# A change to a kernel

A Trainium2 kernel in Tile. Each change is traced through the code before it is run; then its result is given, and at the end why.

## The inputs

From the reference program:

~~~python
D_MODEL = 2048
BATCH = 1
SEQ = 256
DEPTH = 1
CTX_LEN = 256
GRID_W = 64
N_DIR = 2
MIX_WIDTH = D_MODEL
GLA_HEADS = 4
GLA_WIDTH = MIX_WIDTH // 2
GLA_DV = GLA_WIDTH // GLA_HEADS
GLA_DK = GLA_DV // 2
GLA_LR = 16
GLA_NORMALIZER = 16.0
MLSTM_HEADS = 4
MLSTM_WIDTH = MIX_WIDTH - GLA_WIDTH
MLSTM_DV = MLSTM_WIDTH // MLSTM_HEADS
MLSTM_DK = MLSTM_DV // 2
CHUNK = 64
D_FF = 128 * ((8 * D_MODEL // 3 + 127) // 128)
CONV_K = 3
EPS = 1e-6
PROJ_SIZES = (GLA_HEADS * GLA_DK, GLA_HEADS * GLA_DK, GLA_WIDTH, GLA_WIDTH, GLA_LR,
              MLSTM_HEADS * MLSTM_DK, MLSTM_HEADS * MLSTM_DK, MLSTM_WIDTH, MLSTM_WIDTH,
              N_DIR * 2 * MLSTM_HEADS)
PROJ_WIDTH = sum(PROJ_SIZES)
PROJ_SPLITS = tuple(int(s) for s in np.cumsum(PROJ_SIZES)[:-1])
DEPTH_2 = 2
PLE_DIM = 256
POOL_EXPAND = 2
E_POOL = POOL_EXPAND * D_MODEL
POOL_WINDOWS = (2, 4, 8, 16)
N_POOL_GROUPS = len(POOL_WINDOWS)
G_POOL = E_POOL // N_POOL_GROUPS
N_HEADS = D_MODEL // 128
V_DIM = 128
def setup_inputs(seed=0):
    out = dict(first_inputs(seed))
    for name, value in second_inputs(seed + 1).items():
        if name != "x":
            out[name + "_2"] = value
    return out
def setup_inputs(seed=0):
    import zlib
    import numpy as np
    out = dict(_drawn_inputs(seed))
    spreads = {}
    factors = {'mlstm_g_norm': 3.092,
     'conv_b': 8.0,
     'post_norm_2': 2.855,
     'pool_scale_2': 3.519,
     'mla_q_norm_2': 6.518,
     'mla_kv_norm_2': 4.033,
     'ple_norm_2': 23.098}
    for name, (base, spread) in spreads.items():
        noise = np.random.default_rng([zlib.crc32(name.encode()), seed]).standard_normal(out[name].shape)
        drawn = base * np.exp(spread * noise) if base else spread * noise
        out[name] = __import__('jax').numpy.asarray(drawn.astype(out[name].dtype))
    for name, factor in factors.items():
        out[name] = (out[name] * factor).astype(out[name].dtype)
    return out
~~~

## The kernel

This version passes the check below. Parts that the changes do not touch are left out, as marked.

~~~python
import contextlib
import numpy as np
import concourse.bass as bass
import concourse.mybir as mybir
F32 = mybir.dt.float32
F32R = mybir.dt.float32r
I32 = mybir.dt.int32
AF = mybir.ActivationFunctionType
ALU = mybir.AluOpType
AX = mybir.AxisListType
PSUM = bass.MemoryType.PSUM
P = 128
D = 2048
T = 256
EPS = 1e-6
DFF = 5504
NFC = DFF // P
EPOOL = 4096
WINDOWS = (2, 4, 8, 16)
BIG = 1e30
OUTG = ((0, 512), (512, 512), (1024, 512), (1536, 256), (1792, 256))
NG = len(OUTG)
MODS = {"inputs": 1.0, "keys": 1.0, "values": 1.25, "gates": 0.75, "output": 0.5, "ffn": 0.15}
SIDE = {"keys": 1.0, "queries": 1.0, "values": 1.4, "gates": 1.6, "attention": 1.3}
AHEAD = 1000
URGENT = 1500
_CONST_COLS = {}
# ... lines 28 to 32 left out
    def put(name, a):
        nonlocal col
        a = np.asarray(a, np.float32)
        _CONST_COLS[name] = (col, col + a.shape[1])
        parts.append(a)
        col += a.shape[1]
# ... lines 39 to 52 left out
def _level_masks():
    i = np.arange(P)[:, None]
    j = np.arange(P)[None, :]
    m = [(i // (2 * s) == j // (2 * s)) & (i // s != j // s) for s in (1 << n for n in range(7))]
    return np.ascontiguousarray(np.concatenate(m, axis=1), dtype=np.float32)
CONSTS = _consts()
MASKS = _level_masks()
NCONST = CONSTS.shape[1]
class Stream:
    def __init__(self):
        self.gen, self.rate, self.due = None, 0.0, 0.0
    def set(self, gen, rate):
        self.drain()
        self.gen, self.rate, self.due = gen, rate, 0.0
    def step(self):
        if self.gen is not None and next(self.gen, None) is None:
            self.gen = None
        return self.gen is not None
    def tick(self):
        self.due += self.rate
        while self.due >= 1:
            self.due -= 1
            self.step()
    def drain(self):
        while self.step():
            pass
class Kern:
    def __init__(self, tc, a, dbg=None, stop=99):
        self.tc, self.nc, self.a = tc, tc.nc, a
        self.dbg = dbg or {}
        self.stop = stop
        self.uid = 0
        self.mods, self.side = Stream(), Stream()
        self.nacc, self.five = 0, False
    def nm(self, s="t"):
        self.uid += 1
        return f"{s}_{self.uid}"
    def b8(self, shape=(P, 2048), dt=F32):
        return self.pool.tile(list(shape), dt, tag="b8", bufs=14, name=self.nm("b8"))
    def t4(self, shape=(P, 1024), dt=F32):
        return self.pool.tile(list(shape), dt, tag="t4", bufs=4, name=self.nm("t4"))
    def t2(self, shape=(P, 512), dt=F32):
        return self.pool.tile(list(shape), dt, tag="t2", bufs=6, name=self.nm("t2"))
    def t1(self, shape=(P, 256), dt=F32):
        return self.pool.tile(list(shape), dt, tag="t1", bufs=6, name=self.nm("t1"))
    def sm(self, shape, dt=F32):
        return self.pool.tile(list(shape), dt, tag="sm", bufs=28, name=self.nm("sm"))
    def one(self, shape, tag):
        return self.pool.tile(list(shape), F32, tag=tag, bufs=1, name=self.nm(tag))
    def keep(self, shape, name, dt=F32):
        return self.pool.tile(list(shape), dt, tag=name, bufs=1, name=name)
    def acc(self):
        self.nacc += 1
        if self.five and self.nacc % 5 == 0:
            return self.psm()
        return self.psum.tile([P, 512], F32, tag="acc", bufs=4, name=self.nm("acc"))
    def ps(self):
        return self.psum.tile([P, 512], F32, tag="ps", bufs=3, name=self.nm("ps"))
    def psm(self):
        return self.psum.tile([P, 512], F32, tag="mod", bufs=1, name=self.nm("mod"))
    def tap(self, name, ap):
        if name in self.dbg:
            self.nc.sync.dma_start(self.dbg[name], ap.bitcast(F32) if ap.dtype == F32R else ap)
    def c(self, name):
        lo, hi = _CONST_COLS[name]
        return self.cst[:, lo:hi]
    def urgent(self, yes=True):
        return self.tc.high_priority(URGENT) if yes else contextlib.nullcontext()
    def load_raw(self, ap3, nk, ncol):
        raw = self.pool.tile([P, 1024], F32, tag="raw", bufs=4, name=self.nm("raw"))
        rv = raw[:, : nk * ncol].rearrange("p (k n) -> p k n", k=nk)
        self.nc.sync.dma_start(rv, ap3)
        return raw, rv
    def load_w(self, ap3, nk, ncol):
        n = nk * ncol
        raw, _ = self.load_raw(ap3, nk, ncol)
        wh, wl = self.split_w(raw, n)
        return (wh[:, :n].rearrange("p (k n) -> p k n", k=nk),
                wl[:, :n].rearrange("p (k n) -> p k n", k=nk))
    def split_w(self, raw, n):
        nc = self.nc
        wh = self.pool.tile([P, 1024], F32R, tag="wh", bufs=4, name=self.nm("wh"))
        wl = self.pool.tile([P, 1024], F32R, tag="wl", bufs=4, name=self.nm("wl"))
        with self.tc.high_priority(AHEAD):
            nc.scalar.copy(wh[:, :n], raw[:, :n])
            nc.vector.tensor_tensor(out=wl[:, :n], in0=raw[:, :n], in1=wh[:, :n].bitcast(F32), op=ALU.subtract)
        return wh, wl
    def units(self, w, c0, ncol, kts, nk=None):
        nk = nk or max(1, 1024 // ncol)
        kts = list(kts)
        for i in range(0, len(kts), nk):
            ks = kts[i:i + nk]
            self.tick()
            src = w[ks[0] * P:(ks[-1] + 1) * P, c0:c0 + ncol].rearrange("(k p) n -> p k n", p=P)
            wh, wl = self.load_w(src, len(ks), ncol)
            yield ks, wh, wl
    def tick(self):
        self.mods.tick()
        self.side.tick()
    def mm3(self, out, lh, ll, rh, rl, first, last):
        mm = self.nc.tensor.matmul
        mm(out, lh, rh, start=first, stop=False)
        mm(out, lh, rl, start=False, stop=False)
        mm(out, ll, rh, start=False, stop=last)
    def a_form(self, accs, xs, units, k_first, k_last, ncol=512, woff=0):
        for ks, wh, wl in units:
            for acc, (xh, xl) in zip(accs, xs):
                for i, kt in enumerate(ks):
                    self.mm3(acc, xh(kt), xl(kt), wh[:, i, woff:woff + ncol], wl[:, i, woff:woff + ncol],
                             kt == k_first, kt == k_last)
    def b_form(self, accs, xh, xl, units, k_first, k_last, offs=None):
        offs = offs or [i * P for i in range(len(accs))]
        for ks, wh, wl in units:
            for acc, o in zip(accs, offs):
                for i, kt in enumerate(ks):
                    self.mm3(acc, wh[:, i, o:o + P], wl[:, i, o:o + P], xh(kt), xl(kt),
                             kt == k_first, kt == k_last)
    def b2_form(self, accs, f, units, k_first, k_last):
        mm = self.nc.tensor.matmul
        for ks, wh, wl in units:
            for j, acc in enumerate(accs):
                o = slice(j * P, (j + 1) * P)
                for i, kt in enumerate(ks):
                    mm(acc, wh[:, i, o], f.both(kt), start=kt == k_first, stop=False)
                    mm(acc[:, :T], wl[:, i, o], f(kt)[0], start=False, stop=kt == k_last)
    def b2_group(self, w, c0, hx, n=4, kts=range(16)):
        accs = [self.acc() for _ in range(n)]
        kts = list(kts)
        self.b2_form(accs, hx, self.units(w, c0, n * P, kts), kts[0], kts[-1])
        return accs
    def join(self, out, acc):
        t = self.t1()
        self.nc.scalar.copy(t, acc[:, T:])
        self.nc.vector.tensor_tensor(out=out, in0=acc[:, :T], in1=t, op=ALU.add)
    def rstd(self, ss, n, cols=1, keep=None):
        nc = self.nc
        ms = self.sm([P, cols]) if keep is None else keep[:, :cols]
        nc.vector.tensor_scalar(out=ms, in0=ss, scalar1=1.0 / n, scalar2=EPS, op0=ALU.mult, op1=ALU.add)
        r = self.sm([P, cols])
        nc.gpsimd.tensor_tensor(out=r, in0=ms, in1=self.mhalf[:, :cols], op=ALU.pow)
        return r
    def sumsq(self, src, n, out):
        junk = self.junk
        for o in range(0, n, 512):
            w = min(512, n - o)
            self.nc.scalar.activation(out=junk[:, :w], in_=src[:, o:o + w], func=AF.Square,
                                      accum_out=out[:, o // 512:o // 512 + 1])
    def row_rstd(self, src, n=D):
        nc = self.nc
        k = n // 512
        part = self.sm([P, 4])
        self.sumsq(src, n, part)
        if k > 1:
            ss = self.sm([P, 1])
            nc.vector.tensor_reduce(out=ss, in_=part[:, :k], axis=AX.X, op=ALU.add)
        else:
            ss = part[:, :1]
        return self.rstd(ss, n)
    def bcast_row(self, ap1d, n=D):
        t = self.b8()[:, :n]
        self.nc.sync.dma_start(t, ap1d.partition_broadcast(P))
        return t
    def store_split(self, src, h, l):
        nc = self.nc
        nc.scalar.copy(h, src)
        nc.vector.tensor_tensor(out=l, in0=src, in1=h.bitcast(F32), op=ALU.subtract)
    def xposed(self, srcs, kts, dst, scale=None, shift=None, rs=None):
        nc = self.nc
        nt = len(srcs)
        for k0 in range(0, len(kts), 2):
            pair = kts[k0:k0 + 2]
            pt = self.ps()
            pv = pt.rearrange("p (k t) -> p k t", k=2)
            for i, kt in enumerate(pair):
                for t in range(nt):
                    nc.tensor.transpose(pv[:, i, t * P:(t + 1) * P], srcs[t](kt), self.ident)
            for i, kt in enumerate(pair):
                h, l = dst(kt)
                v = pv[:, i, :nt * P]
                if shift is not None:
                    tmp = self.t1()[:, :nt * P]
                    if kt % 2:
                        nc.scalar.activation(out=tmp, in_=v, func=AF.Identity, scale=scale(kt), bias=shift(kt))
                    else:
                        nc.vector.tensor_scalar(out=tmp, in0=v, scalar1=scale(kt), scalar2=shift(kt),
                                                op0=ALU.mult, op1=ALU.add)
                    self.store_split(tmp, h, l)
                elif scale is not None:
                    nc.scalar.activation(out=h, in_=v, func=AF.Copy, scale=scale(kt))
                    nc.vector.scalar_tensor_tensor(out=l, in0=v, scalar=scale(kt), in1=h.bitcast(F32),
                                                   op0=ALU.mult, op1=ALU.subtract)
                else:
                    nc.scalar.copy(h, v)
                    nc.vector.tensor_tensor(out=l, in0=v, in1=h.bitcast(F32), op=ALU.subtract)
    def act_pair(self, nkt, dt=F32R):
        ts = [self.b8((P, 4, 2, T), dt) for _ in range((nkt + 3) // 4)]
        def f(kt):
            t = ts[kt // 4]
            return t[:, kt % 4, 0, :], t[:, kt % 4, 1, :]
        f.both = lambda kt: ts[kt // 4][:, kt % 4].rearrange("p x t -> p (x t)")
        return f
    @staticmethod
    def b_ops(f):
        return (lambda kt: f(kt)[0]), (lambda kt: f(kt)[1])
    @staticmethod
    def a_ops(f, tt):
        s = slice(tt * P, (tt + 1) * P)
        return (lambda kt: f(kt)[0][:, s]), (lambda kt: f(kt)[1][:, s])
    def run(self):
        tc, nc = self.tc, self.nc
        with tc.tile_pool(name="main", bufs=1) as self.pool, \
                tc.tile_pool(name="psum", bufs=1, space=PSUM) as self.psum, \
                tc.tile_pool(name="dram", bufs=1, space=bass.MemoryType.DRAM) as self.dram:
            with self.tc.manual_schedule(engines={mybir.EngineType.SP}):
                self.setup()
                self.mix_in()
# ... lines 269 to 283 left out
    def rows_T(self, srcs, dst, col):
        nc = self.nc
        t = self.t1((P, P))
        r = 0
        for ap in srcs:
            n = ap.shape[0]
            nc.scalar.dma_start(t[r:r + n, :], ap)
            r += n
        pt = self.ps()
        nc.tensor.transpose(pt[:, :r], t[:r, :], self.ident[:r, :r])
        nc.vector.tensor_copy(dst[:, col:col + r], pt[:, :r])
    def setup(self):
        nc, a = self.nc, self.a
        cr = self.t1((P, P))
        with self.urgent():
            nc.sync.dma_start(cr[0:16, :], a["c"].rearrange("b (k p) -> (b k) p", p=P))
            nc.scalar.dma_start(cr[16:32, :], a["c_ctx"].rearrange("(k p) -> k p", p=P))
# ... lines 301 to 309 left out
        self.pp = [self.dram.tile([2, P, D], F32, name=f"pp{i}") for i in range(2)]
        self.ple = self.ple_steps()
        nc.scalar.activation(out=cr[0:32, :], in_=cr[0:32, :], func=AF.Silu)
        self.cs = self.keep([P, 64], "cs")
        nc.vector.memset(self.cs, 0.0)
        pt = self.ps()
        nc.tensor.transpose(pt[:, :32], cr[0:32, :], self.ident[:32, :32])
        cv = self.cs[:, 0:32].rearrange("p (k r) -> p k r", r=2)
        nc.vector.tensor_copy(cv[:, :, 0], pt[:, 0:16])
        nc.vector.tensor_copy(cv[:, :, 1], pt[:, 16:32])
# ... lines 320 to 330 left out
    def rows(ap):
        return ap.rearrange("(k p) -> k p", p=P)
    def tokens(self, i, src):
        for half in range(2):
            self.xt[i + half] = self.b8((P, 2, 1024))
            self.nc.sync.dma_start(self.xt[i + half], src[0, :, half * 1024:(half + 1) * 1024].rearrange(
                "(t p) n -> p t n", p=P))
    def setup_later(self):
        nc, a = self.nc, self.a
        rows = self.rows
        self.lev = self.keep([P, 7 * P], "lev", mybir.dt.uint8)
        t = self.t4()
        nc.scalar.dma_start(t[:, :7 * P], a["masks"])
        nc.vector.tensor_copy(self.lev, t[:, :7 * P])
        self.vec2 = self.keep([P, 104], "vec2")
        self.rows_T([rows(a["pool_scale_2"][0]), a["ple_norm_2"].rearrange("l (k p) -> (l k) p", p=P),
                     rows(a["mla_q_norm_2"][0]), rows(a["mla_kv_norm_2"][0]),
                     a["pre_norm_2"].rearrange("l (k p) -> (l k) p", p=P)], self.vec2, 0)
        self.pscale = self.vec2[:, 0:32]
        self.plen = (self.vec2[:, 32:48], self.vec2[:, 48:64])
        self.qn = self.vec2[:, 64:68]
        self.kvn = self.vec2[:, 68:72]
        self.pre = (self.vec2[:, 72:88], self.vec2[:, 88:104])
        self.convw = self.keep([P, 10 * NFC], "convw")
        cw = a["conv_w"][0].rearrange("a b (k p) -> (a b k) p", p=P)
        for r0 in range(0, 9 * NFC, P):
            r1 = min(9 * NFC, r0 + P)
            last = [rows(a["conv_b"][0])] if r1 == 9 * NFC else []
            self.rows_T([cw[r0:r1, :]] + last, self.convw, r0)
        self.convb = self.convw[:, 9 * NFC:]
    def mod_pe(self, c0, n, secs):
        nc, a = self.nc, self.a
        m = n * len(secs)
        pt = self.psm()[:, :m]
        for k0 in range(0, 16, 4):
            wm = self.b8((P, 4, m))
            for i, sec in enumerate(secs):
                src = a["w_mod"][0, k0 * P:(k0 + 4) * P, sec * D + c0:sec * D + c0 + n]
                nc.sync.dma_start(wm[:, :, i * n:(i + 1) * n], src.rearrange("(k p) n -> p k n", p=P))
            ins = None
            for j in range(4):
                k = k0 + j
                with self.tc.issue_after(ins) if ins is not None else contextlib.nullcontext():
                    ins = nc.tensor.matmul(pt[32 * j:32 * j + 32, :], self.cs[:, 2 * k:2 * k + 32], wm[:, j, :],
                                           start=k < 4, stop=k >= 12, tile_position=(0, 32 * j)).ins
            if k0 < 12:
                yield 1
        ev = self.t2()[:, :m]
        nc.scalar.copy(ev, pt)
        for q in range(m // P):
            nc.tensor.transpose(pt[:, q * P:(q + 1) * P], ev[:, q * P:(q + 1) * P], self.ident)
        pv = self.sm([P, 8])[:, :2 * m // P].rearrange("p (k r) -> p k r", r=2)
        nc.vector.tensor_reduce(out=pv, in_=pt.rearrange("p (q j r) -> p q r j", j=4, r=32)[:, :, 0:2, :], axis=AX.X,
                                op=ALU.add)
        nk = n // P
        s = slice(c0 // P, c0 // P + nk)
        wide = lambda v: v[:, s].unsqueeze(2).broadcast_to([P, nk, 2])
        for i, sec in enumerate(secs):
            dst = self.mod[sec][:, s, :]
            nc.vector.tensor_tensor(out=dst, in0=pv[:, i * nk:(i + 1) * nk], in1=wide(self.bm[sec]), op=ALU.add)
            if sec in (1, 4):
                nc.vector.tensor_tensor(out=dst, in0=dst, in1=wide(self.g1 if sec == 1 else self.g2), op=ALU.mult)
        yield 1
    def mod_vec(self, sec, blk):
        nc, a = self.nc, self.a
        c0 = sec * D + blk * 512
        ev = self.one([P, 512], "ev")
        for k0 in range(0, 16, 2):
            src = a["w_mod"][0, k0 * P:(k0 + 2) * P, c0:c0 + 512].rearrange("(k p) n -> p k n", p=P)
            _, rv = self.load_raw(src, 2, 512)
            for i in range(2):
                cc = self.cs[:, 2 * (k0 + i):2 * (k0 + i) + 1]
                if k0 + i == 0:
                    nc.vector.tensor_scalar(out=ev, in0=rv[:, i, :], scalar1=cc, scalar2=None, op0=ALU.mult)
                else:
                    nc.vector.scalar_tensor_tensor(out=ev, in0=rv[:, i, :], scalar=cc, in1=ev,
                                                   op0=ALU.mult, op1=ALU.add)
            if k0 < 14:
                yield 1
        if sec == 2:
            pt = self.ps()
            nc.tensor.matmul(pt[0:1], self.c("one"), ev, start=True, stop=True)
            b, g = self.t2(), self.t2()
# ... lines 414 to 418 left out
        if sec == 5:
            pt = self.ps()
            nc.tensor.matmul(pt, self.c("one").broadcast_to([P, P]), ev, start=True, stop=True)
            if blk % 2 == 0:
                self.gtr.append(self.t4())
            b = self.t2()
            nc.sync.dma_start(b, a["b_mod"][0, c0:c0 + 512].partition_broadcast(P))
            nc.vector.tensor_tensor(out=self.gtr[-1][:, (blk % 2) * 512:(blk % 2 + 1) * 512], in0=pt, in1=b, op=ALU.add)
            yield 1
            return
        pv = self.ps()[:, :8].rearrange("p (k r) -> p k r", r=2)
        for q in range(4):
            nc.tensor.matmul(pv[:, q, :], ev[:, q * P:(q + 1) * P], self.c("one").broadcast_to([P, 2]),
# ... lines 432 to 434 left out
        dst = self.mod[sec][:, s, :]
# ... lines 436 to 439 left out
    def mod_steps(self):
        self.gtr = []
        self.gtd = self.dram.tile([1, D], F32, name="gtd")
        for b in range(16):
            yield from self.mod_vec(2 + b // 4, b % 4)
            self.mods_done = b + 1
    def mix_in(self):
        nc, a = self.nc, self.a
        w = a["w_in"][0]
        def normalise(i):
            part = self.sm([P, 2, 4])
            with self.urgent():
                for tt in range(2):
                    for q in range(4):
                        v = self.xt[i + q // 2][:, tt, q % 2 * 512:(q % 2 + 1) * 512]
                        if tt:
                            nc.vector.scalar_tensor_tensor(out=self.junk2, in0=v, scalar=1.0, in1=v, op0=ALU.mult,
                                                           op1=ALU.mult, accum_out=part[:, tt, q:q + 1])
                        else:
                            self.square_sum(v, part[:, tt, q:q + 1])
                ss = self.sm([P, 2])
                nc.vector.tensor_reduce(out=ss, in_=part, axis=AX.X, op=ALU.add)
                r = self.rstd(ss, D, 2)
                for half, tt in ((0, 0), (0, 1), (1, 0), (1, 1)):
                    t = self.xt[i + half][:, tt, :]
                    nc.vector.tensor_scalar(out=t, in0=t, scalar1=r[:, tt:tt + 1], scalar2=None, op0=ALU.mult)
        normalise(2)
        hc = self.act_pair(16)
        hl = self.act_pair(16)
        self.hl = hl
        forms = [self.a_ops(hc, 0), self.a_ops(hc, 1), self.a_ops(hl, 0), self.a_ops(hl, 1)]
        gates = self.t2((112, 2, T))
        gk_acc = [self.acc() for _ in range(4)]
        gvc = self.b8((P, 2, 1024))
        self.gv = self.b8((P, 2, 1024))
        blocks = [(k, k + 2) for k in range(0, 16, 2)]
        nb = len(blocks)
        def mod_block(b):
            lo, hi = blocks[b]
            return self.mod_pe(lo * P, (hi - lo) * P, (0, 1))
        def hidden(b, ti):
            kts = list(range(*blocks[b]))
            x, dst = (self.xt[2:4], hl) if ti == 0 else (self.xt[0:2], hc)
            self.xposed([(lambda kt, tt=tt: x[kt // 8][:, tt, kt % 8 * P:(kt % 8 + 1) * P]) for tt in range(2)], kts, dst,
                        scale=lambda kt: self.a1[:, kt, ti:ti + 1], shift=lambda kt: self.s1[:, kt, ti:ti + 1])
        def pieces(b):
            kts = list(range(*blocks[b]))
            def add(dst, acc):
                if b == 0:
                    nc.vector.tensor_copy(dst, acc)
                else:
                    nc.vector.tensor_tensor(out=dst, in0=acc, in1=dst, op=ALU.add)
            order = (2, 3, 0, 1)
            for tt in order:
                self.a_form([gk_acc[tt]], [forms[tt]], ws[b, 0], 0, 15)
                yield 1
            for half in range(2):
                for tt in order:
                    acc = self.ps()
                    self.a_form([acc], [forms[tt]], ws[b, 1 + half], kts[0], kts[-1])
                    add((gvc if tt < 2 else self.gv)[:, tt % 2, half * 512:(half + 1) * 512], acc)
                    yield 1
            acc = self.ps().rearrange("p (i t) -> p i t", i=2)[:112]
            for i, hx in enumerate((hc, hl)):
                for kt in kts:
                    for part in range(2):
                        nc.tensor.matmul(acc[:, i, :], wg[kt // 8][:, kt % 8, :], hx(kt)[part],
                                         start=kt == kts[0] and part == 0, stop=kt == kts[-1] and part == 1)
            add(gates, acc)
            yield 1
        ws = {}
        def weights(b, i):
            if b < nb:
                ws[b, i] = list(self.units(w, 512 + 512 * i, 512, range(*blocks[b])))
        for _ in mod_block(0):
            pass
        hidden(0, 0)
        weights(0, 0)
        self.tokens(0, a["ctx"])
        normalise(0)
        hidden(0, 1)
        weights(0, 1)
        wg = self.gate_weights(w)
        weights(0, 2)
        for b in range(nb):
            mods = mod_block(b + 1) if b + 1 < nb else iter(())
            if b == nb // 2:
                self.setup_later()
                self.mods_done = 0
                self.mods.set(self.mod_steps(), MODS["inputs"])
            weights(b + 1, 0)
            for i, _ in enumerate(pieces(b)):
                if i == 4:
                    weights(b + 1, 1)
                if i == 8:
                    weights(b + 1, 2)
                if i % 2 == 0:
                    next(mods, None)
                if i == 8 and b + 1 < nb:
                    hidden(b + 1, 0)
                if i == 10 and b + 1 < nb:
                    hidden(b + 1, 1)
        self.tap("hl", hl(0)[0])
        self.gkq = self.b8((P, 2, 4, T))
        self.queries = False
        def k_evac(accs, dst, scale):
            kc = []
            for tt in range(4):
                t = self.t2()
                nc.scalar.activation(out=t, in_=accs[tt], func=AF.Copy, scale=scale)
                if tt < 2:
                    kc.append(t)
                    continue
                pt = self.ps()
                for h in range(4):
                    nc.tensor.transpose(pt[:, h * P:(h + 1) * P], t[:, h * P:(h + 1) * P], self.ident)
                nc.vector.tensor_copy(dst[:, :, (tt - 2) * P:(tt - 1) * P], pt.rearrange("p (h t) -> p h t", h=4))
            return kc
        gkc = k_evac(gk_acc, self.gkq[:, 0], 1.0)
        self.gates(gates)
        self.tc.keep_in_program_order(nc.scalar.preload_act_table_set("natural_log_exp_and_others"))
        self.mods.rate = MODS["keys"]
        self.side.set(self.gla_context(gkc, gvc), SIDE["keys"])
        self.mk = self.t4((P, 4, T))
        accs = [self.acc() for _ in range(4)]
        self.a_form(accs, forms, self.units(w, 3600, 512, range(16)), 0, 15)
        self.mkc = k_evac(accs, self.mk, float(P) ** -0.5)
        self.side.set(self.gla_scores(), SIDE["queries"])
        accs = self.b_group(w, 0, hl)
        for h in range(4):
            nc.scalar.activation(out=self.gkq[:, 1, h, :], in_=accs[h], func=AF.Copy, scale=float(P) ** -0.5)
        self.queries = True
        self.mods.rate = MODS["values"]
        self.side.rate = SIDE["values"]
        self.mvd = self.dram.tile([4, P, 1024], F32, name="mvd")
        for g in range(2):
            accs = [self.acc() for _ in range(4)]
            self.a_form(accs, forms, self.units(w, 4112 + 512 * g, 512, range(16)), 0, 15)
            for tt in range(4):
                t = self.t2()
                nc.scalar.copy(t, accs[tt])
                nc.scalar.dma_start(self.mvd[tt, :, g * 512:(g + 1) * 512], t)
        self.side.drain()
    def log_sigmoid(self, xs, ts):
        nc = self.nc
        for t in ts:
            nc.scalar.activation(out=t, in_=t, func=AF.Exp, scale=-1.0)
        for t in ts:
            nc.scalar.activation(out=t, in_=t, func=AF.Ln, bias=1.0)
        for x, t in zip(xs, ts):
            nc.vector.scalar_tensor_tensor(out=x, in0=x, scalar=0.0, in1=t, op0=ALU.min, op1=ALU.subtract)
    def gate_weights(self, w):
        nc, a = self.nc, self.a
        raw = self.t2((P, 16, 32))
        nc.sync.dma_start(raw[:, :, 0:16], w[:, 3072:3088].rearrange("(k p) n -> p k n", p=P))
        nc.sync.dma_start(raw[:, :, 16:32], w[:, 6160:6176].rearrange("(k p) n -> p k n", p=P))
        pad = self.t4((P, 16, 48))
        nc.gpsimd.memset(pad, 0.0)
        nc.vector.tensor_copy(pad[:, :, 0:16], raw[:, :, 0:16])
        gv = raw[:, :, 16:32].rearrange("p k (d t h) -> p k d t h", d=2, t=2)
        for d in range(2):
            for ty in range(2):
                c = 32 + 8 * ty + 4 * d
                nc.vector.tensor_copy(pad[:, :, c:c + 4], gv[:, :, d, ty, :])
        wg = [self.t4((P, 8, 112), F32R) for _ in range(2)]
        for i, t in enumerate(wg):
            src = pad[:, i * 8:i * 8 + 8]
            self.store_split(src, t[:, :, 0:48], t[:, :, 64:112])
            nc.scalar.copy(t[:, :, 48:64], src[:, :, 16:32])
        return wg
    def gates(self, gates):
# ... lines 611 to 630 left out
        nc.vector.tensor_scalar(out=self.logi, in0=g[32:40], scalar1=bg[:, 0:1], scalar2=None, op0=ALU.add)
        pt = self.ps()
        nc.tensor.matmul(pt[0:8], self.ident[32:48, 40:48], g[32:48], start=True, stop=True)
        nc.vector.tensor_scalar(out=self.logf, in0=pt[0:8], scalar1=bg[:, 1:2], scalar2=None, op0=ALU.add)
    def gla_context(self, gkc, gvc):
        nc = self.nc
        Kc, la = self.b8((P, 2, 2, 512)), self.b8((P, 2, 2, 512))
        for d in range(2):
            for tt in range(2):
                pt = self.ps()
                nc.tensor.matmul(pt, self.glr[:, tt * P:(tt + 1) * P], self.wlr[:, d, :], start=True, stop=True)
                nc.scalar.activation(out=Kc[:, d, tt, :], in_=pt, func=AF.Abs)
                nc.scalar.copy(la[:, d, tt, :], pt)
            yield 1
        t = self.t2((8, 512))
        nc.scalar.activation(out=t, in_=self.logf, func=AF.Abs)
        flat = lambda v: v.rearrange("p a b n -> p (a b n)")
        self.log_sigmoid((flat(la), self.logf), (flat(Kc), t))
        yield 1
        for d in range(2):
            tri = self.t1((P, P))
            nc.vector.tensor_scalar(out=tri, in0=self.c("mf" if d == 0 else "mr"), scalar1=1.0, scalar2=None,
                                    op0=ALU.min)
            for tt in range(2):
                other = (d == 0 and tt == 0) or (d == 1 and tt == 1)
                pt = self.ps()
                nc.tensor.matmul(pt, tri, la[:, d, tt, :], start=True, stop=not other)
                if other:
                    nc.tensor.matmul(pt, self.c("one").broadcast_to([P, P]), la[:, d, 1 - tt, :], start=False, stop=True)
                nc.scalar.activation(out=Kc[:, d, tt, :], in_=pt, func=AF.Exp, scale=1.0 / 16)
                nc.vector.tensor_tensor(out=Kc[:, d, tt, :], in0=Kc[:, d, tt, :], in1=gkc[tt], op=ALU.mult)
            yield 1
        self.S = self.b8((P, 2, 4, T))
        for d in range(2):
            for hp in range(2):
                pt = self.ps().rearrange("p (h v) -> p h v", h=2)
                for hh in range(2):
                    h = hp * 2 + hh
                    for tt in range(2):
                        nc.tensor.matmul(pt[:, hh, :], Kc[:, d, tt, h * P:(h + 1) * P],
                                         gvc[:, tt, h * T:(h + 1) * T], start=tt == 0, stop=tt == 1)
                nc.scalar.copy(self.S[:, d, hp * 2:hp * 2 + 2, :], pt)
                yield 1
    def dir_scan(self, out, f, tmp):
        nc = self.nc
        one = self.ones_row
        nc.vector.tensor_tensor_scan(out=out, data0=one, data1=f, initial=0.0, op0=ALU.mult, op1=ALU.add)
        nc.vector.tensor_tensor_scan(out=tmp[:, ::-1], data0=one, data1=f[:, ::-1], initial=0.0,
                                     op0=ALU.mult, op1=ALU.add)
        self.merge_dir(out, tmp)
    def merge_dir(self, out, tmp):
        nc = self.nc
        nc.vector.tensor_scalar(out=tmp, in0=tmp, scalar1=self.c("dirr")[0:8], scalar2=None, op0=ALU.mult)
        nc.vector.scalar_tensor_tensor(out=out, in0=out, scalar=self.c("dirf")[0:8], in1=tmp,
                                       op0=ALU.mult, op1=ALU.add)
    def row8(self):
        return self.t1((8, T))
    def ml_state(self):
        nc = self.nc
        mkc = self.mkc
        mvc = self.b8((P, 2, 4, 257))
        self.mv = self.b8((P, 2, 4, 257))
        for dst, t0 in ((mvc, 0), (self.mv, 2)):
# ... lines 694 to 700 left out
        G = self.one([8, 1], "G")
# ... lines 702 to 708 left out
        nc.scalar.activation(out=g, in_=g, func=AF.Exp)
        pt = self.ps()
        for tt in range(2):
            nc.tensor.transpose(pt[:, tt * 8:tt * 8 + 8], g[:, tt * P:(tt + 1) * P], self.ident[:8, :8])
# ... lines 713 to 716 left out
        for h in range(4):
            for d in range(2):
                pc = self.ps()
                for tt in range(2):
                    vs = self.t2((P, 257))
                    r = tt * 8 + d * 4 + h
                    nc.vector.tensor_scalar(out=vs, in0=mvc[:, tt, h, :], scalar1=wc[:, r:r + 1], scalar2=None,
                                            op0=ALU.mult)
                    nc.tensor.matmul(pc[:, :257], mkc[tt][:, h * P:(h + 1) * P], vs, start=tt == 0, stop=tt == 1)
                nc.scalar.copy(self.C[:, d, h, :], pc[:, :257])
                yield 1
    def b_group(self, w, c0, hx, n=4, kts=range(16)):
        accs = [self.acc()[:, :T] for _ in range(n)]
        kts = list(kts)
        xh, xl = self.b_ops(hx)
        self.b_form(accs, xh, xl, self.units(w, c0, n * P, kts), kts[0], kts[-1])
        return accs
    def a_group(self, w, c0, hx, kts, ncol=512):
        accs = [self.acc()[:, :ncol] for _ in range(2)]
        kts = list(kts)
        self.a_form(accs, [self.a_ops(hx, 0), self.a_ops(hx, 1)], self.units(w, c0, ncol, kts), kts[0], kts[-1],
                    ncol=ncol)
        return accs
    def gate_group(self, w, c0, func, y):
        nc = self.nc
        for g in range(2):
            accs = self.a_group(w, c0 + 512 * g, self.hl, range(16))
            for tt in range(2):
                o = y[:, tt, g * 512:(g + 1) * 512]
                t = self.t2()
                nc.scalar.activation(out=t, in_=accs[tt], func=func)
                nc.vector.tensor_tensor(out=o, in0=o, in1=t, op=ALU.mult)
# ... lines 749 to 759 left out
        def steps():
            yield from self.gla_out(self.scT, self.Qd)
            yield from self.ml_state()
            self.ml_prep()
            yield 1
            yield from self.ml_out()
        self.side.set(steps(), SIDE["gates"])
        accs = self.b_group(w, 3088, self.hl)
# ... lines 768 to 773 left out
    def gla_scores(self):
# ... lines 775 to 781 left out
        for d in range(2):
            for hp in range(2):
                pt = self.ps()
                for hh in range(2):
                    h = hp * 2 + hh
# ... lines 787 to 795 left out
        for d in range(2):
# ... lines 797 to 801 left out
            yield 1
        while not self.queries:
            yield 1
        for it in range(2):
            s = slice(it * P, (it + 1) * P)
            pt = self.ps().rearrange("p (h t) -> p h t", h=4)
            for h in range(4):
                nc.tensor.matmul(pt[:, h, :], gk[:, h, s], gq[:, h, s], start=True, stop=True)
# ... lines 810 to 813 left out
        for n in range(8):
            s = 1 << n
            nb = 1024 // (2 * s)
            kq = self.b8((P, 2, 4, T))
            v = lambda t: t.rearrange("p (b x s) -> p b x s", x=2, s=s)
# ... lines 819 to 850 left out
    def head_norm(self, o, cols):
        nc = self.nc
        part = self.sm([P, 4])
        for i, x in enumerate(o):
            nc.scalar.activation(out=self.junk[:, :T], in_=x, func=AF.Square, accum_out=part[:, i:i + 1])
        return self.rstd(part, T, 4)
# ... lines 857 to 878 left out
    def ml_prep(self):
# ... lines 880 to 885 left out
        G = self.G
# ... lines 887 to 892 left out
        pt = self.ps()
        for tt in range(2):
# ... lines 895 to 902 left out
    def ml_out(self):
        nc = self.nc
        mk, mq = self.mk, self.mq
# ... lines 906 to 908 left out
        def weigh(h, d):
# ... lines 910 to 921 left out
            E = self.t2((P, 384))
# ... lines 923 to 957 left out
        def norm(h):
            part = self.sm([P, 2])
            for jt in range(2):
                x = self.yml[:, jt, h * T:(h + 1) * T]
                nc.scalar.activation(out=self.junk[:, :T], in_=x, func=AF.Square, accum_out=part[:, jt:jt + 1])
            rr = self.rstd(part, T, 2)
            for jt in range(2):
                x = self.yml[:, jt, h * T:(h + 1) * T]
                nc.vector.scalar_tensor_tensor(out=x, in0=x, scalar=rr[:, jt:jt + 1], in1=self.mnorm, op0=ALU.mult,
                                               op1=ALU.mult)
# ... lines 968 to 979 left out
    def mix_out(self):
# ... lines 981 to 984 left out
        for tt in range(2):
# ... lines 986 to 989 left out
        def src(tt):
            def f(kt):
                y = self.ygla if kt < 8 else self.yml
                return y[:, tt, (kt % 8) * P:(kt % 8 + 1) * P]
            return f
        self.xposed([src(0), src(1)], list(range(16)), yT)
        sums = self.sums(1)
        for g, (c0, n) in enumerate(OUTG):
# ... lines 998 to 1009 left out
        self.x1 = self.dram.tile([2, P, D], F32, name="x1")
        for tt in range(2):
# ... lines 1012 to 1021 left out
    def sums(self, kinds):
        return self.pool.tile([P, kinds, 2, NG], F32, tag="sums", bufs=2, name=self.nm("sums"))
    def total(self, sums, kinds):
        tot = self.sm([P, kinds, 2])
        self.nc.vector.tensor_reduce(out=tot, in_=sums, axis=AX.X, op=ALU.add)
        return tot
    def square_sum(self, src, out):
        n = src.shape[-1]
        self.nc.scalar.activation(out=self.junk[:, :n], in_=src, func=AF.Square, accum_out=out)
    def norm_T(self, xs, rs, scale, shift=None):
        nc = self.nc
        dst = self.act_pair(16)
# ... lines 1034 to 1072 left out
        def down(p):
            lo, hi = cuts[p]
            for c0 in range(0, D, 512):
                accs = self.a_group(wd[lo * P:hi * P, :], c0, prods[p], range(hi - lo))
                for tt in range(2):
                    o = dn[tt][:, c0:c0 + 512]
                    if p == 0:
                        nc.scalar.copy(o, accs[tt])
                    else:
                        nc.vector.tensor_tensor(out=o, in0=accs[tt], in1=o, op=ALU.add)
# ... lines 1083 to 1107 left out
        for tt in range(2):
# ... lines 1109 to 1121 left out
        for tt in range(2):
# ... lines 1123 to 1125 left out
    def row_scale(self, r):
        nc = self.nc
        dg = self.t1()
        for tt in range(2):
            nc.vector.tensor_scalar(out=dg[:, tt * P:(tt + 1) * P], in0=self.ident, scalar1=r[:, tt:tt + 1],
                                    scalar2=None, op0=ALU.mult)
        pt = self.ps()[:, :T]
        nc.tensor.matmul(pt, self.c("one").broadcast_to([P, P]), dg, start=True, stop=True)
        self.rcol = r
        self.rrow = self.one([P, 512], "ev")[:, :T]
        nc.scalar.copy(self.rrow, pt)
    def turn_block(self, dst, b, scale):
        self.xposed([(lambda kt, t=t: t[:, kt * P:(kt + 1) * P]) for t in self.x], [2 * b, 2 * b + 1], dst, scale=scale)
    def turn(self, dst, g, scale):
        c0, n = OUTG[g]
        with self.urgent(g == NG - 1):
            for b in range(c0 // 256, (c0 + n) // 256):
                self.turn_block(dst, b, scale)
# ... lines 1144 to 1168 left out
        for g, (c0, n) in enumerate(OUTG):
# ... lines 1170 to 1184 left out
            def update(b):
                s = slice(b * 256, (b + 1) * 256)
                for tt in range(2):
                    x = self.x[tt][:, s]
                    nc.vector.scalar_tensor_tensor(out=x, in0=outs[tt][:, s], scalar=r[:, tt:tt + 1], in1=x,
                                                   op0=ALU.mult, op1=ALU.add)
# ... lines 1191 to 1220 left out
    def ple_fill(self, n):
        for _ in range(n):
            next(self.ple)
# ... lines 1224 to 1229 left out
        for tt in range(2):
            nc.sync.dma_start(pp[tt], self.pp[layer][tt])
        for g, (c0, n) in enumerate(OUTG):
# ... lines 1233 to 1252 left out
    def pool_layer(self):
# ... lines 1254 to 1256 left out
        def u_part(j):
            f = self.act_pair(8)
            for half in range(2):
                accs = self.b2_group(wi, j * 1024 + half * 512, xn)
                self.window(accs, j, lambda i: f(half * 4 + i))
            return f
        def g_part(j):
            t = self.b8((P, 8, T))
            for half in range(2):
                accs = self.b2_group(wi, EPOOL + j * 1024 + half * 512, xn)
                for i in range(4):
                    o = t[:, half * 4 + i, :]
                    self.join(o, accs[i])
                    nc.vector.tensor_tensor(out=o, in0=o, in1=self.rrow, op=ALU.mult)
                    nc.scalar.activation(out=o, in_=o, func=AF.Silu)
            return t
# ... lines 1273 to 1287 left out
        for j in range(4):
# ... lines 1289 to 1291 left out
            if j == 0:
                xd = self.dram.tile([2, P, D], F32, name="xd")
# ... lines 1294 to 1296 left out
        for tt in range(2):
# ... lines 1298 to 1302 left out
    def window(self, accs, j, dst):
        nc = self.nc
        w = WINDOWS[j]
        PAD = 16
        mk = lambda: self.t4((P, 4, PAD + T))
# ... lines 1308 to 1338 left out
        for tt in range(2):
# ... lines 1340 to 1362 left out
    def rope(self, dst, src, tt, n):
        nc = self.nc
        c = self.cos[:, tt, :].unsqueeze(1).broadcast_to([P, n, 32])
        s = self.sin[:, tt, :].unsqueeze(1).broadcast_to([P, n, 32])
        x1, x2 = src[:, :, 0:32], src[:, :, 32:64]
        for o, xa, xb, op in ((dst[:, :, 0:32], x1, x2, ALU.subtract), (dst[:, :, 32:64], x2, x1, ALU.add)):
            t = self.t1((P, n, 32))
            nc.vector.tensor_tensor(out=t, in0=xb, in1=s, op=ALU.mult)
            nc.vector.tensor_tensor(out=o, in0=xa, in1=c, op=ALU.mult)
            nc.vector.tensor_tensor(out=o, in0=o, in1=t, op=op)
    def mla_layer(self):
# ... lines 1374 to 1376 left out
        xd = self.dram.tile([2, P, D], F32, name="xd1")
        for tt in range(2):
# ... lines 1379 to 1381 left out
        for c0, n in ((0, 364), (364, 364), (728, 360)):
# ... lines 1383 to 1386 left out
        for c0, gn in ((0, self.qn), (512, self.kvn)):
# ... lines 1388 to 1399 left out
        pt = self.ps()
        for tt in range(2):
# ... lines 1402 to 1410 left out
        def head_units(w, h0, nh, c0, nc_):
            per = 1024 // (nh * nc_)
            for k0 in range(0, 4, per):
                self.tick()
                raw = self.pool.tile([P, 1024], F32, tag="raw", bufs=4, name=self.nm("raw"))
                rv = raw.rearrange("p (k h c) -> p k h c", k=per, c=nc_)
                for i in range(per):
                    nc.sync.dma_start(rv[:, i], w[k0 + i, :, h0:h0 + nh, c0:c0 + nc_])
                wh, wl = self.split_w(raw, 1024)
                yield (list(range(k0, k0 + per)), wh.rearrange("p (k n) -> p k n", k=per),
                       wl.rearrange("p (k n) -> p k n", k=per))
        def head_b(w, qd, c0, f, dst):
            accs = [self.acc()[:, :T] for _ in range(4)]
            xh, xl = self.b_ops(f)
            self.b_form(accs, xh, xl, head_units(w, qd * 4, 4, c0, P), 0, 3)
            for h in range(4):
                nc.scalar.copy(dst[:, h, :], accs[h])
        def head_a(w, h0, nh, c0, n, f):
            accs = [self.acc() for _ in range(2)]
            self.a_form(accs, [self.a_ops(f, 0), self.a_ops(f, 1)], head_units(w, h0, nh, c0, n), 0, 3)
            return accs
# ... lines 1432 to 1436 left out
        def split(h):
            if yl[h // 8] is None:
                yh[h // 8], yl[h // 8] = [self.b8((P, 8, T), F32R) for _ in range(2)]
            self.store_split(head(ys, h), head(yh, h), head(yl, h))
# ... lines 1441 to 1512 left out
        def turned(es):
            ptr = self.ps()
            for tt in range(2):
                for kt in range(tt + 1):
                    o = (tt + kt) * P
                    nc.tensor.transpose(ptr[:, o:o + P], es[tt][:, kt * P:(kt + 1) * P], self.ident)
            pT = self.t2((P, 384))
            nc.scalar.copy(pT, ptr[:, :384])
            return pT
# ... lines 1522 to 1561 left out
        for tt in range(2):
# ... lines 1563 to 1565 left out
_INS = ["x", "c", "ctx", "c_ctx", "w_mod", "b_mod", "g_norm1", "g_norm2", "w_in", "gla_w_lr", "gla_b_lr",
# ... lines 1567 to 1570 left out
def kernel(**inputs):
# ... lines 1572 to 1578 left out
    for name in _INS + ["consts", "masks"]:
        arr = np.ascontiguousarray(data[name])
        arrays[f"in_{name}_dram"] = arr
        args[name] = nc.dram_tensor(f"in_{name}_dram", arr.shape, _mybir.dt.from_np(arr.dtype),
                                    kind="ExternalInput").ap()
    args["out"] = nc.dram_tensor("out_0_dram", (1, T, D), F32, kind="ExternalOutput").ap()
# ... lines 1585 to 1589 left out
~~~

## The check

Each version is built for the chip and then run in the instruction-level simulator with its race detector on. The run must end, and the outputs must be finite and agree with the reference within bounds. A version can fail by a data race, a semaphore race, a deadlock, NaN or inf, wrong values, a read of memory that it has not written, or a refusal by the build. The simulator fills memory that was never written with NaN and refuses most reads of bytes that still belong to an earlier tile. Tile gives a tile its slot at its first write; tiles of one tag take their slots in the order in which the code first writes them, while other ready work may be reordered; a deadlock over slots is found when the kernel is built. The race detector takes semaphore waits and drains, with what follows from them, as order. Queue order serves between TensorE's matmuls and transposes, except in the row-tile case below; on another engine it does not order a compute instruction's write after an earlier compute instruction's read, whatever the distance. It also counts as data races, when nothing orders them, two engines on one PSUM bank and 32-partition quadrant, reads included; two matmuls from different row tiles of one tiling mode into one bank and quadrant; and two Pool instructions in which different Q7 cores both read or both write the same 16 partitions, the cores being counted from each operand's start partition. A wait on an engine's compute instruction covers its earlier compute instructions. Most reads of SBUF or PSUM bytes last written under another tensor's name are refused, padding included.

## Change 1, to the kernel above

~~~diff
--- before.py
+++ after.py
@@ -358,21 +358,29 @@
             last = [rows(a["conv_b"][0])] if r1 == 9 * NFC else []
             self.rows_T([cw[r0:r1, :]] + last, self.convw, r0)
         self.convb = self.convw[:, 9 * NFC:]
-    def mod_pe(self, c0, n, secs):
+    def mod_pe(self, c0, n, secs, pairs):
         nc, a = self.nc, self.a
         m = n * len(secs)
         pt = self.psm()[:, :m]
+        wms = []
         for k0 in range(0, 16, 4):
             wm = self.b8((P, 4, m))
             for i, sec in enumerate(secs):
                 src = a["w_mod"][0, k0 * P:(k0 + 4) * P, sec * D + c0:sec * D + c0 + n]
                 nc.sync.dma_start(wm[:, :, i * n:(i + 1) * n], src.rearrange("(k p) n -> p k n", p=P))
+            wms.append(wm)
+            if pairs and len(wms) == 1:
+                yield 1
+                continue
             ins = None
-            for j in range(4):
-                k = k0 + j
-                with self.tc.issue_after(ins) if ins is not None else contextlib.nullcontext():
-                    ins = nc.tensor.matmul(pt[32 * j:32 * j + 32, :], self.cs[:, 2 * k:2 * k + 32], wm[:, j, :],
-                                           start=k < 4, stop=k >= 12, tile_position=(0, 32 * j)).ins
+            for wm, k1 in ((wms[-1], k0), (wms[0], k0 - 4))[:len(wms)]:
+                for j in range(4):
+                    k = k1 + j
+                    with self.tc.issue_after(ins) if ins is not None else contextlib.nullcontext():
+                        ins = nc.tensor.matmul(pt[32 * j:32 * j + 32, :], self.cs[:, 2 * k:2 * k + 32], wm[:, j, :],
+                                               start=k0 < 8 and k1 == k0 if pairs else k0 == 0,
+                                               stop=k0 == 12 and (k1 < k0 or not pairs), tile_position=(0, 32 * j)).ins
+            wms = []
             if k0 < 12:
                 yield 1
         ev = self.t2()[:, :m]
@@ -470,13 +478,15 @@
         forms = [self.a_ops(hc, 0), self.a_ops(hc, 1), self.a_ops(hl, 0), self.a_ops(hl, 1)]
         gates = self.t2((112, 2, T))
         gk_acc = [self.acc() for _ in range(4)]
+        early = 2
+        mk0 = self.b8((P, 4, 512))
         gvc = self.b8((P, 2, 1024))
         self.gv = self.b8((P, 2, 1024))
         blocks = [(k, k + 2) for k in range(0, 16, 2)]
         nb = len(blocks)
         def mod_block(b):
             lo, hi = blocks[b]
-            return self.mod_pe(lo * P, (hi - lo) * P, (0, 1))
+            return self.mod_pe(lo * P, (hi - lo) * P, (0, 1), b > 1)
         def hidden(b, ti):
             kts = list(range(*blocks[b]))
             x, dst = (self.xt[2:4], hl) if ti == 0 else (self.xt[0:2], hc)
@@ -499,6 +509,12 @@
                     self.a_form([acc], [forms[tt]], ws[b, 1 + half], kts[0], kts[-1])
                     add((gvc if tt < 2 else self.gv)[:, tt % 2, half * 512:(half + 1) * 512], acc)
                     yield 1
+            if b < early:
+                for tt in order:
+                    acc = self.ps()
+                    self.a_form([acc], [forms[tt]], ws[b, 3], kts[0], kts[-1])
+                    add(mk0[:, tt, :], acc)
+                    yield 1
             acc = self.ps().rearrange("p (i t) -> p i t", i=2)[:112]
             for i, hx in enumerate((hc, hl)):
                 for kt in kts:
@@ -510,7 +526,7 @@
         ws = {}
         def weights(b, i):
             if b < nb:
-                ws[b, i] = list(self.units(w, 512 + 512 * i, 512, range(*blocks[b])))
+                ws[b, i] = list(self.units(w, 512 + 512 * i if i < 3 else 3600, 512, range(*blocks[b])))
         for _ in mod_block(0):
             pass
         hidden(0, 0)
@@ -521,6 +537,7 @@
         weights(0, 1)
         wg = self.gate_weights(w)
         weights(0, 2)
+        weights(0, 3)
         for b in range(nb):
             mods = mod_block(b + 1) if b + 1 < nb else iter(())
             if b == nb // 2:
@@ -533,6 +550,8 @@
                     weights(b + 1, 1)
                 if i == 8:
                     weights(b + 1, 2)
+                    if b + 1 < early:
+                        weights(b + 1, 3)
                 if i % 2 == 0:
                     next(mods, None)
                 if i == 8 and b + 1 < nb:
@@ -542,11 +561,15 @@
         self.tap("hl", hl(0)[0])
         self.gkq = self.b8((P, 2, 4, T))
         self.queries = False
-        def k_evac(accs, dst, scale):
+        def k_evac(accs, dst, scale, part=None):
             kc = []
             for tt in range(4):
                 t = self.t2()
-                nc.scalar.activation(out=t, in_=accs[tt], func=AF.Copy, scale=scale)
+                if part is None:
+                    nc.scalar.activation(out=t, in_=accs[tt], func=AF.Copy, scale=scale)
+                else:
+                    nc.vector.tensor_tensor(out=t, in0=accs[tt], in1=part[:, tt, :], op=ALU.add)
+                    nc.scalar.mul(t, t, scale)
                 if tt < 2:
                     kc.append(t)
                     continue
@@ -562,8 +585,8 @@
         self.side.set(self.gla_context(gkc, gvc), SIDE["keys"])
         self.mk = self.t4((P, 4, T))
         accs = [self.acc() for _ in range(4)]
-        self.a_form(accs, forms, self.units(w, 3600, 512, range(16)), 0, 15)
-        self.mkc = k_evac(accs, self.mk, float(P) ** -0.5)
+        self.a_form(accs, forms, self.units(w, 3600, 512, range(2 * early, 16)), 2 * early, 15)
+        self.mkc = k_evac(accs, self.mk, float(P) ** -0.5, mk0)
         self.side.set(self.gla_scores(), SIDE["queries"])
         accs = self.b_group(w, 0, hl)
         for h in range(4):
~~~

### Trace

1. The diff, hunk by hunk.
- `mod_pe` takes `pairs`: two `wm` tiles (tag "b8", bufs=14) are loaded before 8 matmuls into `pt` (tag "mod"). The start and stop flags are new.
- `early = 2`; new tile `mk0`, tag "b8", shape (128, 4, 512), 8192 bytes per partition.
- `mod_block` passes `pairs = b > 1`.
- `pieces`: for b = 0, 1, four more groups on tag "ps", reading `ws[b, 3]` and writing `mk0`.
- `weights`: i = 3 loads columns 3600 to 4112, tags "raw", "wh", "wl", bufs=4 each.
- `weights(0, 3)` before the loop; `weights(1, 3)` at i == 8 of b = 0.
- `k_evac` gains `part`: a VectorE add and a ScalarE multiply.
- The mLSTM key product covers kt 4..15 and adds `mk0`.

2. Flags without pairs (blocks 0, 1). `wms` has length 1, so only (wm, k0) runs. start is `k0 == 0`, that is k = 0..3, one per quadrant j. stop is `k0 == 12`, k = 12..15. These equal the old `k < 4` and `k >= 12`.

3. Flags with pairs (blocks 2..7). k0 = 0 loads and yields. k0 = 4 runs k 4..7 with start true (`k0 < 8 and k1 == k0`), then k 0..3 with start false. `wms = []` follows. k0 = 8 loads and yields. k0 = 12 runs k 12..15 with start and stop false, then k 8..11 with stop true. Could one start clear another group's bits? The Trainium skill, "PSUM — Partial Sum Buffer", states that a first matmul clears the bank only on the quadrants it writes. Each j writes partitions 32j..32j+32 and starts once, at its first matmul. All 16 k are summed, each with its own `wm[:, j, :]`.

4. Yield counts. Both modes yield after k0 = 0, 4, 8 and once at the end: 4 yields. `next(mods, None)` runs at i = 0, 2, 4, 6. The fourth call completes the `self.mod` writes before `hidden(b + 1, 0)` at i == 8. With the extra pieces i runs 0..16 for b < 2, and indices 4, 8 and 10 still fall inside the value pieces 4..11.

5. Slots of "wh" and "wl", 4 each. One `weights` call has `nk = 1024 // 512 = 2` and two kts, so it takes one slot of each. Write order: #1 ws[0,0], #2 ws[0,1], #3 ws[0,2], #4 ws[0,3], #5 ws[1,0], #6 ws[1,1], #7 ws[1,2], #8 ws[1,3], #9 ws[2,0].
- #5 is written before `pieces(0)` and needs #1 freed by pieces 0..3. Those read `hc`, `hl` and #1 only, so no data cycle arises.
- #6 (at i = 4) needs #2, last read at piece 7.
- #7 and #8 (at i = 8) need #3 (piece 11) and #4 (piece 15).
- #9 needs #5, read by pieces 0..3 of b = 1.
Each of the splits #5 to #9 is now traced ahead of the last of the pieces that free its slot. Does that close a cycle on ScalarE or VectorE? A tile gets its slot at its first write and other ready work may be reordered, so `nc.scalar.copy(wh...)` is held while the `add` of pieces 5..15 proceeds.

6. The sync queue under `manual_schedule(engines={SP})`. The cautious reading is program order. Raw #n needs raw #(n−4) split, which needs the readers of wh #(n−8) finished. Raw #9 is traced before `pieces(1)` and needs split #5, hence pieces 0..3 of b = 0, traced earlier. Raw #10 needs split #6, hence piece 7 of b = 0. Raw #12 (ws[3,0]) needs split #8, hence piece 15 of b = 0. From b = 4 the `load_raw` calls of `mod_vec` join the tag; their readers follow at once and need only `cs` and `ev`. Every such wait points backward in the trace.

7. Tag "b8", 14 slots, counted during the block loop. `xt[0..3]`: 4, all read at least until `hidden(4, ·)`. `hc` and `hl`: 4 tiles each, first written at blocks 0, 2, 4, 6 (kt // 4). `gvc`, `gv`: 2, from b = 0. `mk0`: 1, from b = 0 until the second `k_evac`. `wm`: 1, or 2 with pairs.
- During b = 1 (`mod_block(2)`): 4 + 2 + 3 + 2 wm = 11, then `hidden(2, ·)` adds 2 tiles with wm freed: 11.
- During b = 3 (`mod_block(4)`): `xt[0]` and `xt[2]` cover kt 0..7 (`x[kt // 8]`), last read by `hidden(3, ·)` at b = 2. This corrects the count above: they are free from then on. 2 + 4 + 3 + 2 = 11, later 2 + 6 + 3 = 11.
- During b = 5: 2 + 6 + 3 + 2 = 13, then `hidden(6, ·)`: 2 + 8 + 3 = 13.
- During b = 6 (`mod_block(7)`): `xt[1]`, `xt[3]` (read by `hidden(7, ·)`), 8 hidden tiles (read to the end), `gvc`, `gv`, `mk0` make 13. One slot is left.

8. Pairs with one free slot. In `mod_block(7)`, k0 = 0 writes the first `wm`: 14 live. k0 = 4 needs a fifteenth. Can the first `wm` be released? Its readers are k 0..3, which accumulate onto `pt` after the start matmuls k 4..7, and those read the second `wm`. The order `((wms[-1], k0), (wms[0], k0 - 4))` makes the release depend on the tile that is waiting. Can another tile free a slot? `xt[1]` and `xt[3]` are released by `hidden(7, ·)`, which reads `a1`, `s1` at kt 14, 15. The lines binding `a1` and `s1` are left out of `setup`, but `mod_pe` with secs (0, 1) writes `self.mod[sec][:, s, :]` for exactly those kt, after these matmuls. `hc`, `hl`, `gvc`, `gv` and `mk0` all have readers after block 7. The old code held 12 + 1 wm = 13 here; the new one needs 13 + 2 = 15 against 14. The wait is circular whatever the scheduling. Any b8 tile held by left-out lines would only bring it earlier, at the 13 of b = 5.

9. Later "b8" use, had the loop finished. `xt` freed: 8 + 3 = 11, `gkq` 12, `Kc` and `la` 14. `self.S` waits for `la`, whose last read precedes it. That fits.

10. Values of `mk0`. `add` copies at b == 0 and adds at b == 1, covering kt 0..3 for all four tt. The later group starts at `k_first = 4`. `k_evac` reads one PSUM input and one SBUF input, then scales the sum, all in fp32; `mk0[:, tt, :]` is written under its own name before that read.

11. Weighing. Flags, yield counts, weight slots and values close in steps 2 to 6 and 10. Step 8 finds a slot cycle on tag "b8" in `mod_block(7)` at the latest, independent of schedule. It rests on the release points of `xt` and on the source of `a1` and `s1`. A deadlock over slots is found at build, before any simulation, so the forecast is a deadlock.

Verdict before the run: it deadlocks (chance of passing: 7 in 100).

### Result

The version deadlocked.

~~~text
DeadlockException: Deadlock detected!
Tile b8_283_1523 (needed by I-1524, InstDMACopy from kernel.py::370) is waiting for a slot of tag 'b8' of pool 'main' (bufs=14); all of that tag's slots are held by b8_11_120, b8_12_121, b8_13_122, b8_14_123, b8_15_124, b8_16_125, b8_17_126, b8_18_127, b8_24_133, b8_25_134, b8_26_135, b8_282_1508, b8_3_72, b8_41_197.
If the tiles on a line above must be live at the same time, raise bufs= for their tag or give some of them another tag.
  line 1608, in kernel: with _tile.TileContext(nc, schedule_with_timeline_sim=True) as tc:
~~~

## Trying a fix

Step 8 found it: `b8_283_1523`, written at line 370, is the second `wm`; `b8_282_1508`, the first, is among the 14 holders. One repair is to let the first `wm` be read and released without the second; ascending order does, keeping pairs and `mk0`.

~~~diff
--- before.py
+++ after.py
@@ -374,11 +374,10 @@
                 continue
             ins = None
-            for wm, k1 in ((wms[-1], k0), (wms[0], k0 - 4))[:len(wms)]:
+            for wm, k1 in zip(wms, (k0 - 4, k0)[-len(wms):]):
                 for j in range(4):
                     k = k1 + j
                     with self.tc.issue_after(ins) if ins is not None else contextlib.nullcontext():
                         ins = nc.tensor.matmul(pt[32 * j:32 * j + 32, :], self.cs[:, 2 * k:2 * k + 32], wm[:, j, :],
-                                               start=k0 < 8 and k1 == k0 if pairs else k0 == 0,
-                                               stop=k0 == 12 and (k1 < k0 or not pairs), tile_position=(0, 32 * j)).ins
+                                               start=k1 == 0, stop=k1 == 12, tile_position=(0, 32 * j)).ins
             wms = []
             if k0 < 12:
~~~

With one free slot, k 0..3 need only the first `wm`; their completion frees it for the second load, and k 8..11 do likewise. Each quadrant starts at k1 == 0 and stops at k1 == 12 in both modes. The risk is later use of "b8": `mk0`, `gkq`, `Kc` and `la` bring it to 14, and `self.S` must wait for `la`. That wait points backward, but left-out lines keep some doubt. Chance of passing: 85 in 100.

The patched version passed the check.

The run confirms that the build now orders every tile and that the values hold; the patched version was not run on a chip. It cures the fault: the first `wm` is released without the second. It gives up the change's newest-first matmul order everywhere and, in block 7, loading both `wm` tiles before the first matmul. `bufs=14` raised to 15 is another place; whether the space allows it is untested.

## Why change 1 failed

The deciding rule comes from the message: a tile gets no slot while all of its tag's slots are held. A holder that can be released only after the waiting tile has been read never makes room. Before the change, each `wm` was read by its own four matmuls, which needed no later `wm`, so one free slot was enough for the last block. The cycle lies in the code's dependences.

On a chip. The build stops while the instructions are being ordered, so no program exists and nothing reaches a chip.

The trace in hindsight. Step 8 decided it, and the build bears it out.

- Step 7, "all read at least until `hidden(4, ·)`": `xt[0]` and `xt[2]` are last read by `hidden(3, ·)`; the step corrected itself.
- Step 8, "Any b8 tile held by left-out lines would only bring it earlier": one more at b = 5 gives 13 + 1 = 14, which fits; two would be needed. Nor is b = 5 the first 13: step 7 skips b = 2, with 4 + 4 + 3 + 2 = 13, and b = 4, with 2 + 6 + 3 + 2 = 13. The message leaves room for none at block 7.

Step 8 rested on the left-out binding of `a1` and `s1`, step 6 on a guess about `manual_schedule`, step 5 on reordering around held splits. The patched version keeps those weight loads and `mk0`, so its pass bears out the conclusions of steps 5, 6, 9 and 10 for the build and simulator; it does not show that the guess in step 6 is right. It replaces the start and stop flags, so its pass does not bear out the reversed flags of step 3.

To carry over. When a change keeps two tiles of a shared tag live together or adds a long-lived tile to it, count the tag's live tiles on every trip of the loop, including the last, where tiles first written late are all held. Wherever the count exceeds the tag's slots, check whether a holder can be released without the tile that waits.
